# A change to a kernel

A Trainium2 kernel in raw Bass. Each change is traced through the code before it is run; then its result is given, and at the end why.

## The inputs

From the reference program:

~~~python
D_MODEL = 1024
BATCH = 1
SEQ = 256
DEPTH = 4
DEC_BATCH = 8
DEC_SEQ = 1
PAST_LEN = 1024
PAGE_SIZE = 128
N_MIXERS = 3
PLE_DIM = 256
D_FF = 4 * D_MODEL
NORM_EPS = 1e-6
CONV_W = 4
SSD_EXPAND = 2
SSD_D_INNER = SSD_EXPAND * D_MODEL
SSD_HEAD_DIM = 64
SSD_HEADS = SSD_D_INNER // SSD_HEAD_DIM
SSD_GROUPS = 8
SSD_STATE = 128
SSD_CONV_DIM = SSD_D_INNER + 2 * SSD_GROUPS * SSD_STATE
SSD_IN_DIM = SSD_D_INNER + SSD_CONV_DIM + SSD_HEADS
SSD_CHUNK = 128
MOBA_HEADS = 8
MOBA_HEAD_DIM = D_MODEL // MOBA_HEADS
MOBA_BLOCK = 256
MOBA_TOPK = 3
MOBA_QBLOCK = 8
LRU_WIDTH = D_MODEL
LRU_BLOCKS = 8
LRU_BLOCK_W = LRU_WIDTH // LRU_BLOCKS
LRU_C = 8.0
N_SSD_LAYERS = (DEPTH + 2) // 3
N_MOBA_LAYERS = (DEPTH + 1) // 3
N_LRU_LAYERS = DEPTH // 3
N_PAGES = PAST_LEN // PAGE_SIZE
N_POOL_PAGES = (DEC_BATCH * N_PAGES * 5) // 4
kernel_name = 'ssd_moba_rglru_hybrid_step'
~~~

The reference program's inputs, by name, type and shape:

~~~text
x_prompt: float32 [1, 256, 1024]
x_sample: float32 [8, 1, 1024]
state_ssd_conv: float32 [2, 8, 3, 4096]
state_ssd: float32 [2, 8, 32, 64, 128]
cache_k: float32 [1, 80, 128, 8, 128]
cache_v: float32 [1, 80, 128, 8, 128]
page_table: int32 [8, 8]
state_lru_conv: float32 [1, 8, 3, 1024]
state_lru: float32 [1, 8, 1024]
p_prompt: float32 [4, 1, 256, 256]
p_sample: float32 [4, 8, 1, 256]
norm_mix: float32 [4, 1024]
norm_mlp: float32 [4, 1024]
norm_ple: float32 [4, 1024]
norm_final: float32 [1024]
ssd_w_in: float32 [2, 1024, 6176]
ssd_conv_w: float32 [2, 4, 4096]
ssd_conv_b: float32 [2, 4096]
ssd_dt_bias: float32 [2, 32]
ssd_a_log: float32 [2, 32]
ssd_d: float32 [2, 32]
ssd_norm: float32 [2, 2048]
ssd_w_out: float32 [2, 2048, 1024]
moba_w_qkv: float32 [1, 1024, 3072]
moba_w_o: float32 [1, 1024, 1024]
lru_w_in: float32 [1, 1024, 2048]
lru_conv_w: float32 [1, 4, 1024]
lru_conv_b: float32 [1, 1024]
lru_w_a: float32 [1, 8, 128, 128]
lru_b_a: float32 [1, 8, 128]
lru_w_x: float32 [1, 8, 128, 128]
lru_b_x: float32 [1, 8, 128]
lru_lambda: float32 [1, 1024]
lru_w_out: float32 [1, 1024, 1024]
mlp_w_up: float32 [4, 1024, 4096]
mlp_w_down: float32 [4, 4096, 1024]
ple_w_proj: float32 [4, 256, 1024]
ple_w_gate: float32 [4, 1024, 1024]
~~~

## The kernel

This version passes the check below. Parts that the changes do not touch are left out, as marked.

~~~python
from contextlib import ExitStack
import concourse.bass as bass
from concourse import mybir
F32 = mybir.dt.float32
F32R = mybir.dt.float32r
I32 = mybir.dt.int32
ALU = mybir.AluOpType
ACT = mybir.ActivationFunctionType
AX = mybir.AxisListType.X
ds = bass.ds
P = 128
D = 1024
KT = D // P
SEQ = 256
NB = 8
T = SEQ + NB
# ... lines 17 to 19 left out
LAST = CW - 1 + NB
CHUNK = 256
CONVD = 4096
CT = CONVD // P
XT = 16
HEADS = 32
GROUPS = 8
PLE = 256
MH = 8
PAGES = 8
PGX = 4
# ... lines 31 to 34 left out
TILE_B = T * 4
# ... lines 36 to 52 left out
def build_trunk(nc, t_in, t_out):
# ... lines 54 to 56 left out
    with ctx:
        def sb(name, shape, dt=F32):
            return ctx.enter_context(nc.sbuf_tensor(name, shape, dt))
        def sem(name):
            return ctx.enter_context(nc.semaphore(name))
# ... lines 62 to 70 left out
        ident = sb("ident", [P, P])
        ones = sb("ones", [P, P])
        zeros = sb("zeros", [P, 64])
# ... lines 74 to 87 left out
        ptab = sb("ptab", [1, NB * PAGES], I32)
        base = (nc.sbuf_base + 31) // 32 * 32
        arena_bytes = (nc.sbuf_usable_end - base) // 32 * 32
        ctx.enter_context(nc.sbuf_tensor("arena", [P, arena_bytes // 4 - 8], F32))
        def at(name, shape, off, dt=F32):
            n = 4
            for x in shape[1:]:
                n *= x
            assert off % 32 == 0 and off + n <= arena_bytes - 32, (name, off, n, arena_bytes)
            return nc.alloc_sbuf_tensor_at(name, shape, dt, offset=base + off)
        x0 = 2 * XT * TILE_B + XT * TILE_B + 2 * 18944 + 2 * 2144
        x1 = x0 + 3 * KT * TILE_B
        def row(off, items):
            got = {}
            for name, shape, *dt in items:
                n = 4
                for x in shape[1:]:
                    n *= x
                n = (n + 31) // 32 * 32
                if off < x1 and off + n > x0:
                    off = x1
                got[name] = at(name, shape, off, *dt)
                off += n
            return got, off
        xg = at("xg", [P, KT, T], x0)
        xH = at("xH", [P, KT, T], x0 + KT * TILE_B, F32R)
        xL = at("xL", [P, KT, T], x0 + 2 * KT * TILE_B, F32R)
        A0, _ = row(0, [("xrow", [P, 2, D]), ("xrow8", [NB, D]), ("rowA", [104, P]), ("rowB", [96, P]),
                        ("rowC", [P, P]), ("rowD", [P, P]), ("rowE", [64, P])])
        Z, o1 = row(0, [("zs", [P, XT, T]), ("xbc", [P, CT, T])])
        grp, o2 = row(o1, [(f"{n}{b}", s) for b in range(2) for n, s in (
            ("stg", [P, 3, SEQ]), ("sel", [HEADS, 4, P]), ("cbm", [P, 3 * P]), ("xd", [P, 2, 4, 64]),
            ("xde", [P, 2, 4, 64]), ("btm", [P, 2, P]), ("seg", [P, 4, 3 * P]), ("stout", [P, 2, P]))])
        assert o2 + 2 * 2144 == x0
        stt = at("stt", [P, NB, XT * P], x1 - NB * XT * P * 4)
        stx = [stt[:, NB - 1 - n, :].rearrange("p (i c) -> p i c", i=XT) for n in range(NB)]
        bcr, _ = row(2 * XT * TILE_B, [("bcH", [NB, 2 * D], F32R), ("bcL", [NB, 2 * D], F32R)])
        otm, _ = row(XT * TILE_B, [(f"out{b}", [P, XT, P]) for b in range(2)])
        cst, _ = row(o1, [("cst", [NB * 3, CONVD])])
        orow, _ = row(0, [("orow", [LAST, CONVD])])
        cprod, _ = row(o1 + 16384, [("cprod", [P, CT, NB, 3])])
        ysp, o4 = row(o1, [("yH", [P, XT, T], F32R), ("yL", [P, XT, T], F32R)])
        ysq, _ = row(XT * TILE_B, [("ysq", [P, XT, T])])
        gnb, _ = row(2 * XT * TILE_B, [("grs", [GROUPS, T])])
        S, o5 = row(max(o2, o4), [("T0", [P, 2, 268]), ("T1", [P, 2, 268]), ("rawlast", [P, CT, LAST]),
                                     ("spre", [P, CT, NB])])
        cstT, _ = row(o5, [("stT", [P, CT, NB * 3])])
        hv2, _ = row(o5, [("acum", [HEADS, SEQ]), ("vals", [HEADS, 17]), ("hv", [P, XT, 17]),
                          ("tm", [P, 6, HEADS]), ("xdts", [P, XT, NB]), ("ys", [P, XT, NB]),
                          ("ysb0", [P, XT]), ("ysb1", [P, XT]), ("selS0", [NB, P], F32R), ("selS1", [NB, P], F32R), ("bvec", [HEADS, 2])])
        hv3, _ = row(o5 - 4 * CT * NB, [("dx", [P, XT, NB])])
        hv_, _ = row(o1 + 33024, [("wdt", [P, KT, HEADS]), ("R", [HEADS, XT, 17]), ("dt", [HEADS, T]), ("dA", [HEADS, T])])
        dte_, _ = row(o1 + 22784, [("dte", [HEADS, SEQ])])
        xth, _ = row(o1 + 24576, [(f"xth{b}", [P, 4, T]) for b in range(2)])
        spl, _ = row(o1 + 16384, [(f"sp{k}", [HEADS, T]) for k in range(6)])
        M, m1 = row(0, [("qkv", [P, 3 * MH, T]), ("att", [P, KT, T]), ("rowS", [NB, 3, D])])
        pg, m2 = row(m1, [(f"pg{j}", [P, MH, P]) for j in range(PAGES)])
# ... lines 145 to 158 stand in the diff
                        ("hs", [P, KT, T]), ("a2", [P, KT, T]), ("lcst", [NB * 3, D]), ("lst", [NB, D]), ("lstT", [P, KT, NB * 3]),
                        ("lh0", [P, KT, NB]), ("lspre", [P, KT, NB]), ("lrow", [LAST, D]), ("hrow", [9, D]),
                        ("lpr", [P, KT, NB, 3])])
        ml, m0 = row(0, [("aH", [P, 32, T], F32R), ("aL", [P, 32, T], F32R)])
        pin, m0b = row(m0, [("pH", [P, KT, T], F32R), ("pL", [P, KT, T], F32R)])
        mrl, _ = row(m0, [(f"{n}{b}", [P, 2, T]) for b in range(2) for n in ("rl", "ac")])
        mpl, _ = row(m0b, [("wp", [P, 2, D]), ("prow", [P, 2, PLE]), ("prow8", [NB, PLE]),
                     ("pT", [P, 2, T]), ("t1", [P, 2, T])])
        ml.update(mrl)
        ml.update(mpl)
        aH, aL = ml["aH"], ml["aL"]
        ao, _ = row(0, [("oH", [P, KT, T], F32R), ("oL", [P, KT, T], F32R)])
        lo_, _ = row(2 * KT * TILE_B + KT * 268 * 4, [("oH", [P, KT, T], F32R)])
        lo2, _ = row(4 * KT * TILE_B + KT * 268 * 4, [("oL", [P, KT, T], F32R)])
        fin, _ = row(0, [("yfin", [P, KT, T]), ("yrow", [P, 2, D]), ("yrow8", [NB, D])])
        G = [ctx.enter_context(nc.psum_tensor(f"G{p}", [P, 2, 512], F32)) for p in range(2)]
        A = [ctx.enter_context(nc.psum_tensor(f"A{p}", [P, 2, 512], F32)) for p in range(2)]
        bank = [A[0][:, 0, :], A[0][:, 1, :], A[1][:, 0, :], A[1][:, 1, :],
                G[0][:, 0, :], G[0][:, 1, :], G[1][:, 0, :], G[1][:, 1, :]]
        kv_bank, score_bank, pt_bank, out_bank = bank[4:8]
# ... lines 179 to 208 left out
        s_yz, s_ysq, s_gv, s_gs, s_yn, s_yh, s_mixh, s_mixl = (
            sem("s_yz"), sem("s_ysq"), sem("s_gv"), sem("s_gs"), sem("s_yn"), sem("s_yh"), sem("s_mixh"), sem("s_mixl"))
# ... lines 211 to 216 left out
        s_mpT, s_mpt, s_mo, s_moe = sem("s_mpT"), sem("s_mpt"), sem("s_mo"), sem("s_moe")
        s_kst = [sem(f"s_kst{b}") for b in range(2)]
        s_tab = sem("s_tab")
        s_pg = [sem(f"s_pg{j}") for j in range(PAGES)]
        s_px = [sem(f"s_px{k}") for k in range(PGX)]
# ... lines 222 to 225 left out
        s_att, s_pr = sem("s_att"), sem("s_pr")
        s_vd, s_vo, s_vt = sem("s_vd"), sem("s_vo"), sem("s_vt")
# ... lines 228 to 261 left out
        def skewed(eng, n, front, back, mid=lambda g, b: None):
# ... lines 263 to 284 left out
        def _(sp):
            def loads(st, first=0, last=None):
                w = weights(st)
                def body(it):
                    for u in range(unroll_of(st)):
# ... lines 290 to 293 left out
                        if st["kq"] == 1:
                            cols, kq = r * CHUNK, 0
                        else:
                            cols, kq = (it * (unroll_of(st) // st["kq"]) + u // st["kq"]) * CHUNK, u % st["kq"]
# ... lines 298 to 307 left out
            for i in range(DEPTH):
# ... lines 309 to 338 left out
                elif i == 1:
# ... lines 340 to 346 left out
                    for hh in range(MH):
                        b = hh % 2
                        sp.wait_ge(s_msc, hh + 1)
                        sp.dma_start(kp[hh], mh[f"kvt{b}"][:, 0:2]).then_inc(s_kst[b], 16)
                        sp.dma_start(vp[hh], mh[f"kvt{b}"][:, 2:4]).then_inc(s_kst[b], 16)
# ... lines 352 to 365 left out
                if i == 1:
                    for b in range(2):
                        sp.wait_ge(s_kst[b], 32 * MH // 2)
# ... lines 369 to 377 left out
        def _(pe):
            mm = nc.tensor.matmul
            def tr(out, in_, k):
                return nc.tensor.transpose(out, in_, ident[0:k, 0:k])
            def norm_sum(n):
                pe.wait_ge(s_ssq, n + 1)
                mm(bank[0][:, 0:T], ones[:], ssq[:, 0, :], start=True, stop=False)
                mm(bank[0][:, 0:T], ones[:], ssq[:, 1, :], start=False, stop=True).then_inc(s_var, 1)
# ... lines 386 to 429 left out
            tr(bank[2][:, 256:320], A0["rowE"][:], 64).then_inc(s_tp0, 1)
            pe.wait_ge(s_init, 1)
            def ssd(i, q):
                def conv_state(it, u):
                    if is_first(it) and u == 1:
                        pe.wait_ge(s_wdt, 16 * (q + 1))
                        for k in range(KT):
                            t_ = mm(bank[1][0:HEADS, 0:T], hv_["wdt"][:, k, :], xg[:, k, :], start=(k == 0), stop=(k == KT - 1))
                        t_.then_inc(s_dtp, 1)
# ... lines 439 to 441 left out
                    for k in range(CT):
                        t_ = tr(bank[2 + k // 16][:, (k % 16) * 24:(k % 16 + 1) * 24],
                                cst["cst"][:, k * P:(k + 1) * P], 24)
                    t_.then_inc(s_cT, 1)
# ... lines 446 to 455 left out
                def front(g, b):
                    pe.wait_ge(s_stg, g + 1 + GROUPS * q)
                    if not (isinstance(g, int) and g == 0):
                        pe.wait_ge(s_xd, g + GROUPS * q)
                    else:
                        pe.wait_ge(s_dt7, q + 1)
                    stg = grp[f"stg{b}"]
                    for c in range(2):
                        for t in range(2):
                            tr(bank[0][:, (2 * c + t) * P:(2 * c + t + 1) * P], stg[:, t, c * P:(c + 1) * P], P)
                        tr(bank[1][:, c * P:(c + 1) * P], stg[:, 2, c * P:(c + 1) * P], P)
                    xc = Z["xbc"]
                    cg = xc[:, ds(g + 24, 1), 0:SEQ].rearrange("p o t -> p (o t)")
                    mm(bank[2][:, 0:SEQ], stg[:, 2, 0:P], cg, start=True, stop=True)
                    mm(bank[2][:, SEQ:3 * P], stg[:, 2, P:SEQ],
                       xc[:, ds(g + 24, 1), P:SEQ].rearrange("p o t -> p (o t)"), start=True, stop=True).then_inc(s_tp, 1)
                    pe.wait_ge(s_sel, g + 1 + GROUPS * q)
                    if not (isinstance(g, int) and g == 0):
                        pe.wait_ge(s_seg, g + GROUPS * q)
                    for r in range(4):
                        t_ = mm(G[0][:, r // 2, (r % 2) * SEQ:(r % 2 + 1) * SEQ], grp[f"sel{b}"][:, r, :], hv2["acum"][:],
                                start=True, stop=True)
                    t_.then_inc(s_ar, 1)
                def back(g, b):
                    pe.wait_ge(s_M, g + 1 + GROUPS * q)
                    pe.wait_ge(s_M2, g + 1 + GROUPS * q)
                    pe.wait_ge(s_xde, g + 1 + GROUPS * q)
                    if not (isinstance(g, int) and g == 0):
                        pe.wait_ge(s_yev, g + GROUPS * q)
                    w, xd, xde = grp[f"seg{b}"], grp[f"xd{b}"], grp[f"xde{b}"]
                    for r in range(4):
                        o = G[1][64 * (r % 2):64 * (r % 2) + 64, r // 2, 0:SEQ]
                        mm(o, xd[:, 0, r, :], w[:, r, 0:SEQ], start=True, stop=False)
                        mm(G[1][64 * (r % 2):64 * (r % 2) + 64, r // 2, P:SEQ], xd[:, 1, r, :], w[:, r, SEQ:3 * P],
                           start=False, stop=True)
                    for t in range(2):
                        for c in range(2):
                            t_ = mm(G[1][:, t, SEQ:3 * P], xde[:, c, 2 * t:2 * t + 2, :].rearrange("s r p -> s (r p)"),
                                    grp[f"btm{b}"][:, c, :], start=(c == 0), stop=(c == 1), skip_group_check=True)
                    t_.then_inc(s_back, 1)
                skewed(nc.tensor, GROUPS, front, back)
                pe.wait_ge(s_yev, GROUPS * (q + 1))
                for k in range(16):
                    t_ = tr(bank[k // 4][0:NB, (k % 4) * P:(k % 4 + 1) * P], Z["xbc"][:, XT + k, SEQ:T], P)
                t_.then_inc(s_brT, 1)
                pe.wait_ge(s_brE, q + 1)
                with nc.tensor.Fori(0, NB // 2) as it:
                    for b in range(2):
                        pe.wait_ge(s_ssel, it * 2 + (b + 1 + NB * q))
                        pe.wait_ge(s_ot, it * 2 + (b + (NB + 2) * q + 1))
                        for c in range(4):
                            if c == 2:
                                pe.wait_ge(s_bcf, it * 2 + (b + (NB + 2) * q + 1))
                            mm(bank[4 * b + c], hv2[f"selS{b}"][:], bcr["bcH"][:, c * 512:(c + 1) * 512], start=True, stop=False)
                            t_ = mm(bank[4 * b + c], hv2[f"selS{b}"][:], bcr["bcL"][:, c * 512:(c + 1) * 512],
                                    start=False, stop=True)
                            if c == 1:
                                t_.then_inc(s_bb, 1)
                        t_.then_inc(s_bc, 1)
                for g in range(GROUPS):
                    pe.wait_ge(s_yss, GROUPS * q + g + 1)
                    t_ = mm(bank[0][0:GROUPS, 0:T], gsel[:, g, :], ysq["ysq"][:, 2 * g, :], start=(g == 0), stop=(g == GROUPS - 1))
                t_.then_inc(s_gv, 1)
                pe.wait_ge(s_grow, q + 1)
                pe.wait_ge(s_gs, q + 1)
                for g in range(GROUPS):
                    if g >= 4:
                        pe.wait_ge(s_yn, GROUPS * q + g - 3)
                    mm(bank[g % 4][:, 0:T], grow[:, g * P:(g + 1) * P], gnb["grs"][:], start=True, stop=True).then_inc(s_gb, 1)
                def conv_rows(it, u):
# ... lines 526 to 529 left out
                    for k in range(16):
                        t_ = tr(bank[k // 4][0:LAST, (k % 4) * P:(k % 4 + 1) * P], S["rawlast"][:, 16 * (u - 1) + k, :], P)
                        if k % 4 == 3:
                            t_.then_inc(s_orT, 1)
                project(stage[i, "ssd_out"], ysp["yH"], ysp["yL"], after=conv_rows, pairs=mix_count(i) - GROUPS)
            def moba():
                project(stage[1, "qkv"], xH, xL, norm=3)
                qkv, S_ = M["qkv"], slice(SEQ, T)
                pe.wait_ge(s_ev, stage[1, "qkv"]["c0"] + 12)
                for j, dst in enumerate((A[0], A[1], G[0])):
                    for hh in range(MH):
                        t_ = tr(dst[0:NB, hh // 4, (hh % 4) * P:(hh % 4 + 1) * P], qkv[:, 8 * j + hh, S_], P)
                    t_.then_inc(s_rowT, 1)
                for n in range(NB):
                    if n < 2:
                        pe.wait_ge(s_row, n + 1)
                    else:
                        pe.wait_ge(s_kd, PAGES * (n - 1))
                    for c in range(2):
                        t_ = mm(A[n % 2][:, c, :], ident[0:NB, n:n + 1].to_broadcast([NB, P]),
                                M["rowS"][:, 0, c * 512:(c + 1) * 512], start=True, stop=True)
                    t_.then_inc(s_qbc, 1)
                pe.wait_ge(s_kall, 1)
                for j in range(PAGES):
                    tr(A[0][0:64, j // 4, (j % 4) * P:(j % 4 + 1) * P], ms["sS"][:, j, :], P)
                mm(bank[3][0:64, 0:1], ms["qk"][:].rearrange("p b h -> p (b h)"), ones[:, 0:1],
                   start=True, stop=True).then_inc(s_sT, 1)
                pe.wait_ge(s_sP, 1)
                for j in range(PAGES):
                    tr(bank[2][:, j * 64:(j + 1) * 64], ms["sR"][:, j * P:(j + 1) * P], 64)
                mm(bank[3][:, 0:64], ones[0:64, :], ms["dg"][:], start=True, stop=True).then_inc(s_sPT, 1)
                def front(hh):
                    if hh == 0:
                        pe.wait_ge(s_row, 3)
                    else:
                        pe.wait_ge(s_msc, hh)
                    for j in range(4):
# ... lines 567 to 622 stand in the diff
                def states(it, u):
                    if not (is_first(it) and u == 3):
                        return
                    pe.wait_ge(s_lld, 16 * 4)
                    for k in range(KT):
                        tr(bank[2][:, k * 24:(k + 1) * 24], L["lcst"][:, k * P:(k + 1) * P], 24)
                    for k in range(KT):
                        t_ = tr(bank[2][:, 192 + k * 8:200 + k * 8], L["lst"][:, k * P:(k + 1) * P], 8)
                    t_.then_inc(s_lT, 1)
                def gates(n):
# ... lines 633 to 637 left out
                    mm(A[n % 2][:, 0, 0:T], L["wax"][:, n, :], L["xc"][:, n, :], start=True, stop=True)
                    mm(A[n % 2][:, 1, 0:T], L["wax"][:, 8 + n, :], L["xc"][:, n, :], start=True, stop=True).then_inc(s_lg, 1)
# ... lines 640 to 647 left out
                def rows(it, u):
# ... lines 649 to 651 left out
                    for k in range(KT):
                        tr(A[0][0:LAST, k // 4, (k % 4) * P:(k % 4 + 1) * P], L["XR"][:, k, 256:256 + LAST], P)
                    for k in range(KT):
                        t_ = tr(A[1][0:9, k // 4, (k % 4) * P:(k % 4 + 1) * P], L["hs"][:, k, 255:T], P)
                    t_.then_inc(s_loT, 1)
                pe.wait_ge(s_mixl, mix_count(2))
                project(stage[2, "lru_out"], lo_["oH"], lo2["oL"], after=rows)
            def mlp_ple(i):
# ... lines 660 to 662 left out
                for k in range(2):
                    for c in range(2):
                        tr(A[0][:, k, c * P:(c + 1) * P], ml["prow"][:, c, k * P:(k + 1) * P], P)
                    t_ = tr(A[0][:, k, SEQ:T], ml["prow8"][:, k * P:(k + 1) * P], NB)
                t_.then_inc(s_pT, 1)
# ... lines 668 to 672 left out
                def proj(u):
# ... lines 674 to 677 left out
                    for m in range(2):
                        for k in range(2):
                            t_ = mm(A[(u + 1) % 2][:, m, 0:T], ml["wp"][:, k, (2 * u + m) * P:(2 * u + m + 1) * P],
                                    ml["pT"][:, k, :], start=(k == 0), stop=(k == 1))
                    t_.then_inc(s_pj, 1)
# ... lines 683 to 689 left out
            for i in range(DEPTH):
                if i in SSD_LAYERS:
                    ssd(i, i // 3)
                elif i == 1:
# ... lines 694 to 699 left out
            for k in range(KT):
                pe.wait_ge(s_fin, k + 1)
                for c in range(2):
                    tr(G[c][:, k // 4, (k % 4) * P:(k % 4 + 1) * P], fin["yfin"][:, k, c * P:(c + 1) * P], P)
                t_ = tr(A[1][0:NB, k // 4, (k % 4) * P:(k % 4 + 1) * P], fin["yfin"][:, k, SEQ:T], P)
            t_.then_inc(s_finT, 1)
        @block.scalar
        def _(act):
            fn = nc.scalar.activation
            def split(st, it, u):
# ... lines 710 to 716 left out
                fn(whi[u % 2][:], raw[(u + 2) % 4][:], ACT.Copy).then_inc(s_hi, 1)
# ... lines 718 to 731 left out
            def high(n, r):
# ... lines 733 to 735 left out
                fn(split_input(n)[0][:, ds(r * 2, 2), :], xg[:, ds(r * 2, 2), :], ACT.Copy).then_inc(s_xh, 1)
# ... lines 737 to 772 left out
            for u in range(2):
                act.wait_ge(s_raw[u], 16)
                fn(whi[u][:], raw[u][:], ACT.Copy).then_inc(s_hi, 1)
            for r in range(4):
                high(0, r)
            def ssd(i, q):
                xbc, zs, seq = Z["xbc"], Z["zs"], slice(0, SEQ)
                c0 = stage[i, "xbc"]["c0"]
                def tap(r, u):
# ... lines 782 to 787 left out
                    fn(S["rawlast"][:, ds(r * 2, 2), :], S[f"T{u % 2}"][:, :, SEQ:SEQ + LAST], ACT.Copy).then_inc(s_last, 1)
# ... lines 789 to 818 left out
                def stage_in(g, b):
# ... lines 820 to 822 left out
                    fn(grp[f"stg{b}"][:, 0:2, :], xbc[:, ds(g * 2, 2), seq], ACT.Copy)
                    fn(grp[f"stg{b}"][:, 2, :], xbc[:, ds(g + XT, 1), seq].rearrange("p o t -> p (o t)"), ACT.Copy).then_inc(s_stg, 1)
                    fn(grp[f"sel{b}"][:], ident[0:HEADS, ds(g * 4, 4)].unsqueeze(2).to_broadcast([HEADS, 4, P]), ACT.Copy).then_inc(s_sel, 1)
# ... lines 826 to 841 left out
                for a in range(2):
                    fn(bcr["bcH"][:, a * D:(a + 1) * D], A[a][0:NB].rearrange("b a n -> b (a n)"), ACT.Copy).then_inc(s_brH, 1)
                def decayed(n):
                    for t in range(XT):
                        blk = stt[:, ds(n * -1 + (NB - 1), 1), t * P:(t + 1) * P].rearrange("p o n -> p (o n)")
                        f = fn(blk, blk, ACT.Copy, scale=hv2["hv"][:, t, ds(n + 8, 1)])
# ... lines 848 to 860 left out
                with nc.scalar.Fori(0, GROUPS) as g:
                    act.wait_ge(s_yn, g + (GROUPS * q + 1))
                    fn(ysp["yH"][:, ds(g * 2, 2), :], zs[:, ds(g * 2, 2), :], ACT.Copy).then_inc(s_yh, 1)
                def conv_rows(it, u):
                    if is_first(it) and u in (1, 2):
                        for k in range(4):
                            act.wait_ge(s_orT, 8 * q + 4 * (u - 1) + k + 1)
                            half = slice((4 * u + k - 4) * 512, (4 * u + k - 3) * 512)
                            fn(orow["orow"][:, half], bank[k][0:LAST, :], ACT.Copy).then_inc(s_orE, 1)
                splits_out(stage[i, "ssd_out"], 3 * i + 1, after=conv_rows)
            def moba():
                splits(stage[1, "qkv"], norm=3)
                for j, src in enumerate((A[0], A[1], G[0])):
                    act.wait_ge(s_rowT, j + 1)
                    fn(M["rowS"][:, j, :], src[0:NB].rearrange("b a n -> b (a n)"), ACT.Copy).then_inc(s_row, 1)
                with nc.scalar.Fori(0, NB // 2) as it:
                    for b in range(2):
                        for j in range(PAGES):
                            act.wait_ge(s_km, it * 16 + (8 * b + j + 1))
                            for hh in range(4):
                                f = fn(pg[f"pg{j}"][:, hh, :], pg[f"pg{j}"][:, hh, :], ACT.Copy, accum_out=ms[f"sq{b}"][:, j, hh:hh + 1])
                            f.then_inc(s_ka, 1)
                act.wait_ge(s_sR, 1)
                fn(ms["sR"][:, 0:1025], ms["sR"][:, 0:1025], ACT.Exp, scale=SCALE, bias=ms["gsc"][:, 2:3],
                   accum_out=ms["gsc"][:, 3:4]).then_inc(s_sE, 1)
                def weigh(hh):
                    act.wait_ge(s_msc, hh + 1)
                    b = hh % 2
                    sc, nm, rs = mh[f"sc{b}"], mh[f"nm{b}"], mh[f"rs{b}"]
                    fn(sc[:, 0:P], sc[:, 0:P], ACT.Exp, scale=SCALE, bias=nm[:, 0:1], accum_out=rs[:, 0:1])
                    fn(sc[:, P:3 * P], sc[:, P:3 * P], ACT.Exp, scale=SCALE, bias=nm[:, 1:2], accum_out=rs[:, 1:2]).then_inc(s_mex, 1)
                def turned(hh):
                    act.wait_ge(s_mpT, hh + 1)
                    if hh >= 2:
# ... lines 895 to 915 stand in the diff
                XR, xc, thr, la = L["XR"], L["xc"], L["thr"], L["la"]
                def gate_tanh(k):
                    act.wait_ge(s_lg, k + 1)
                    fn(thr[:, k, :], A[k % 2][:, 0, 0:T], ACT.Tanh, scale=0.5, bias=lsp["bah"][:, k:k + 1])
                    fn(L["thi"][:, k, :], A[k % 2][:, 1, 0:T], ACT.Tanh, scale=0.5, bias=lsp["bxh"][:, k:k + 1]).then_inc(s_lth, 1)
                for u in range(4):
                    split(st, 0, u)
                    if u == 0:
                        root(6)
                    if u:
                        act.wait_ge(s_lgl, u)
                        fn(L["a2"][:, 2 * u - 2:2 * u, :], L["a2"][:, 2 * u - 2:2 * u, :], ACT.Tanh, scale=GELU_A).then_inc(s_lgt, 1)
                halves = (slice(0, 4), slice(4, 8))
# ... lines 929 to 950 left out
                for n, s4 in enumerate(halves):
                    act.wait_ge(s_lv, n + 1)
                    fn(thr[:, s4], thr[:, s4], ACT.Sqrt).then_inc(s_lsq, 1)
                for n, s4 in enumerate(halves):
                    act.wait_ge(s_ly, n + 1)
                    fn(lo_["oH"][:, s4], xc[:, s4], ACT.Copy).then_inc(s_mixh, 1)
                split(st, 1, 3)
                def rows(it, u):
# ... lines 959 to 961 left out
                    fn(L["lrow"][:], A[0][0:LAST].rearrange("p a n -> p (a n)"), ACT.Copy).then_inc(s_loE, 1)
                    fn(L["hrow"][:], A[1][0:9].rearrange("p a n -> p (a n)"), ACT.Copy).then_inc(s_loE, 1)
# ... lines 964 to 1000 left out
            for i in range(DEPTH):
                if i in SSD_LAYERS:
                    ssd(i, i // 3)
                elif i == 1:
# ... lines 1005 to 1011 left out
            fn(fin["yrow8"][:], A[1][0:NB].rearrange("p a b -> p (a b)"), ACT.Copy).then_inc(s_finE, 1)
        @block.gpsimd
        def _(pool):
# ... lines 1015 to 1048 left out
            def ssd(i, q):
# ... lines 1050 to 1073 left out
                def group(g, b):
# ... lines 1075 to 1083 left out
                    gp.tensor_tensor(seg, seg, grp[f"cbm{b}"][:].unsqueeze(1).to_broadcast([P, 4 - DH, 3 * P]), ALU.mult).then_inc(s_M2, 1)
# ... lines 1085 to 1089 left out
                def selector(n, b):
                    if not (isinstance(n, int) and n < 2):
                        pool.wait_ge(s_bc, n + (NB * q - 1))
                    gp.tensor_copy(hv2[f"selS{b}"][:], ident[0:NB, ds(n, 1)].to_broadcast([NB, P])).then_inc(s_ssel, 1)
# ... lines 1094 to 1106 left out
                gp.tensor_copy(grow.rearrange("p (g c) -> p g c", g=GROUPS),
                               ident[0:GROUPS, 0:GROUPS].unsqueeze(2).to_broadcast([GROUPS, GROUPS, P])).then_inc(s_grow, 1)
            def moba():
# ... lines 1110 to 1115 left out
                def key_page(n, j):
                    if not (isinstance(n, int) and n == 0):
                        pool.wait_ge(s_kd, n * PAGES + (j - 7))
                        pool.wait_ge(s_ka, n * PAGES + (j - 7))
                    page(t_in["cache_k"], n * PAGES + j, pg[f"pg{j}"], s_pg[j])
                def value_page(turn, s):
                    if isinstance(turn, int) and turn == 0:
                        if s >= PGX:
                            pool.wait_ge(s_kd, PAGES * (NB - 1) + s - PGX + 1)
                            pool.wait_ge(s_ka, PAGES * (NB - 1) + s - PGX + 1)
                    else:
                        pool.wait_ge(s_vd, turn * RING + (s - RING + 1))
# ... lines 1128 to 1182 left out
        def _(dve):
# ... lines 1184 to 1304 left out
            def ssd(i, q):
# ... lines 1306 to 1308 left out
                def sample_conv():
# ... lines 1310 to 1320 left out
                    V.tensor_tensor(S["spre"][:], S["spre"][:], colE[:, q * CT:(q + 1) * CT].unsqueeze(2).to_broadcast([P, CT, NB]), ALU.add).then_inc(s_cE, 1)
# ... lines 1322 to 1363 left out
                V.tensor_tensor_scan(acum[:], ones[0:HEADS, 0:1].to_broadcast([HEADS, SEQ]), dA[:, seq], 0.0, ALU.mult, ALU.add).then_inc(s_dt3, 1)
# ... lines 1365 to 1368 left out
                V.tensor_tensor(hv_["R"][:], vals[:].unsqueeze(1).to_broadcast([HEADS, XT, 17]),
                                pairsel[:].unsqueeze(2).to_broadcast([HEADS, XT, 17]), ALU.mult).then_inc(s_dt5, 1)
# ... lines 1371 to 1392 left out
                def front(g, b):
                    dve.wait_ge(s_tp, g + (GROUPS * q + 1))
                    if not (isinstance(g, int) and g < 2):
                        dve.wait_ge(s_back, g + (GROUPS * q - 1))
                    xd, btm, cbm, seg = (grp[f"{n}{b}"] for n in ("xd", "btm", "cbm", "seg"))
                    for c in range(2):
                        V.tensor_tensor(xd[:, c], bank[0][:, c * SEQ:(c + 1) * SEQ].rearrange("s (r p) -> s r p", p=64),
                                        tm[:, c, ds(g * 4, 4)].unsqueeze(2).to_broadcast([P, 4, 64]), ALU.mult)
                    if not (isinstance(g, int) and g < 2):
                        dve.wait_ge(s_xde, g + (GROUPS * q - 1))
                    V.tensor_copy(btm[:], bank[1][:, 0:SEQ].rearrange("s (c n) -> s c n", c=2))
                    V.tensor_tensor(cbm[:], bank[2][:, 0:3 * P], tri[:], ALU.mult).then_inc(s_xd, 1)
                    dve.wait_ge(s_ar, g + (GROUPS * q + 1))
                    for r in range(4):
                        at_ = G[0][:, r // 2, (r % 2) * SEQ:(r % 2 + 1) * SEQ]
                        V.tensor_scalar(seg[:, r, 0:SEQ], at_, tm[:, 2, ds(g * 4 + r, 1)], 0.0, ALU.subtract, ALU.min)
                        f = V.tensor_scalar(seg[:, r, SEQ:3 * P], at_[:, P:SEQ], tm[:, 3, ds(g * 4 + r, 1)], 0.0, ALU.subtract, ALU.min)
                    f.then_inc(s_seg, 1)
# ... lines 1411 to 1414 left out
                def back(g, b):
                    dve.wait_ge(s_back, g + (GROUPS * q + 1))
                    y = S[f"T{b}"]
                    for t in range(2):
                        V.scalar_tensor_tensor(y[:, t, seq], xbc[:, ds(g * 2 + t, 1), seq].rearrange("p o t -> p (o t)"),
                                               hv[:, ds(g * 2 + t, 1), 16:17].rearrange("p o v -> p (o v)"), G[1][:, t, seq], ALU.mult, ALU.add)
                    dve.drain()
                    if not (isinstance(g, int) and g < 2):
                        dve.wait_ge(s_sto[b], g * 8 + (8 * GROUPS * q - 8 * b))
                    zz = zs[:, ds(g * 2, 2), seq]
                    V.scalar_tensor_tensor(zz, y[:, :, seq], 0.5, zz, ALU.mult, ALU.mult)
                    V.tensor_copy(grp[f"stout{b}"][:], G[1][:, :, SEQ:3 * P]).then_inc(s_yev, 1)
                skewed(V, GROUPS, front, back, mid)
# ... lines 1428 to 1430 left out
                for a in range(2):
                    dve.wait_ge(s_brH, 2 * q + a + 1)
                    f = V.tensor_tensor(bcr["bcL"][:, a * D:(a + 1) * D], A[a][0:NB].rearrange("b a n -> b (a n)"),
# ... lines 1434 to 1437 left out
                V.tensor_tensor(dx[:], xs, hv[:, :, 16:17].to_broadcast([P, XT, NB]), ALU.mult)
                dve.drain().then_inc(s_bcf, 2)
                dve.nop().then_inc(s_ot, 2)
                def outer(n):
                    bb = (A[0], G[0])[n % 2]
                    dve.wait_ge(s_bb, n + NB * q + 1)
                    V.tensor_tensor(otm[f"out{n % 2}"][:].rearrange("p (g e) n -> p g e n", e=2),
                                    bb[:].rearrange("p a (g n) -> p (a g) n", n=P).unsqueeze(2).to_broadcast([P, GROUPS, 2, P]),
                                    xdts[:, :, n].rearrange("p (g e) -> p g e", e=2).unsqueeze(3).to_broadcast([P, GROUPS, 2, P]),
                                    ALU.mult).then_inc(s_ot, 1)
                def contract(n):
                    cc, ysb = (A[1], G[1])[n % 2], hv2[f"ysb{n % 2}"]
                    dve.wait_ge(s_bc, n + NB * q + 1)
                    dve.wait_ge(s_hn, n + NB * q + 1)
                    for t in range(XT):
                        w = slice((t // 2 % 4) * P, (t // 2 % 4) * P + P)
# ... lines 1454 to 1480 left out
                        f = V.scalar_tensor_tensor(zs[:, 2 * g + t, :], zs[:, 2 * g + t, :], colB[:, c:c + 1],
                                                   bank[g % 4][:, 0:T], ALU.mult, ALU.mult)
                    f.then_inc(s_yn, 1)
                    if g:
                        yn_low(g - 1)
                yn_low(GROUPS - 1)
                evacs_out(stage[i, "ssd_out"], add_h, 3 * i + 1)
            def moba():
                qkv, att = M["qkv"], M["att"]
                def qkv_out(r, p):
# ... lines 1491 to 1497 stand in the diff
                        n = it * 2 + b
                        dve.wait_ge(s_qbc, n + 1)
                        for j in range(PAGES):
                            dve.wait_ge(s_pg[j], n * 16 + 16)
                            V.tensor_tensor(pg[f"pg{j}"][:, 0:4, :], pg[f"pg{j}"][:, 0:4, :],
                                            A[b][:, 0, :].rearrange("p (h d) -> p h d", h=4), ALU.mult).then_inc(s_km, 1)
                            for hh in range(4, MH):
                                f = V.tensor_tensor_reduce(pg[f"pg{j}"][:, hh, :], pg[f"pg{j}"][:, hh, :], A[b][:, hh // 4, (hh % 4) * P:(hh % 4 + 1) * P],
                                                           1.0, 0.0, ALU.mult, ALU.add, ms[f"sq{b}"][:, j, hh:hh + 1])
                            f.then_inc(s_kd, 1)
                        dve.drain()
                        dve.wait_ge(s_ka, n * PAGES + PAGES)
                        V.tensor_copy(ms["sS"][:, :, ds(n * 8, 8)], ms[f"sq{b}"][:])
                dve.drain().then_inc(s_kall, 1)
                sR, gs, geq, gsc = ms["sR"], ms["gsum"], ms["geq"], ms["gsc"]
                dve.wait_ge(s_sT, 1)
                V.tensor_copy(sR[:, 0:1024], A[0][0:64].rearrange("p a n -> p (a n)"))
                V.tensor_copy(sR[:, 1024:1025], bank[3][0:64, 0:1])
                dve.drain()
                blocks = sR[:, 0:1024].rearrange("p (n k) -> p n k", n=BLOCKS)
                V.tensor_reduce(gs[:], blocks, AX, ALU.add)
                dve.drain()
                V.tensor_reduce(gsc[:, 0:1], gs[:], AX, ALU.min)
# ... lines 1521 to 1523 left out
                V.tensor_reduce(gsc[:, 1:2], geq[:], AX, ALU.max)
                dve.drain()
                V.tensor_scalar(geq[:], geq[:], gsc[:, 1:2], -BIG, ALU.is_equal, ALU.mult)
                dve.drain()
                V.tensor_tensor(blocks, blocks, geq[:].unsqueeze(2).to_broadcast([64, BLOCKS, 256]), ALU.add)
                dve.drain()
                V.tensor_reduce(gsc[:, 4:5], sR[:, 0:1025], AX, ALU.max)
                dve.drain()
                V.tensor_scalar(gsc[:, 2:3], gsc[:, 4:5], -SCALE, None, ALU.mult).then_inc(s_sR, 1)
                dve.wait_ge(s_sE, 1)
                V.reciprocal(gsc[:, 5:6], gsc[:, 3:4])
                dve.drain()
                V.tensor_scalar(sR[:, 0:1025], sR[:, 0:1025], gsc[:, 5:6], None, ALU.mult)
# ... lines 1537 to 1543 stand in the diff
                V.tensor_tensor(ov, qkv[:, 16:24, S_].rearrange("p h b -> p b h"), ms["bco"][:].rearrange("p (b h) -> p b h", h=MH), ALU.mult)
                def scores(hh):
                    dve.wait_ge(s_mtp, hh + 1)
                    b = hh % 2
                    if hh >= 2:
                        dve.wait_ge(s_mo, hh - 1)
                        dve.wait_ge(s_kst[b], 16 * hh - 16 * b)
                    sc, mx, nm = mh[f"sc{b}"], mh[f"mx{b}"], mh[f"nm{b}"]
                    V.tensor_copy(mh[f"kvt{b}"][:], kv_bank.rearrange("p (j d) -> p j d", j=4))
                    V.tensor_tensor(sc[:], score_bank[:, 0:3 * P], amask[:], ALU.add)
                    dve.drain()
                    V.tensor_reduce(mx[:, 0:1], sc[:, 0:P], AX, ALU.max)
                    V.tensor_reduce(mx[:, 1:2], sc[:, P:3 * P], AX, ALU.max)
                    dve.drain()
                    V.tensor_scalar(nm[:], mx[:], -SCALE, None, ALU.mult).then_inc(s_msc, 1)
                def shares(hh):
                    dve.wait_ge(s_mex, hh + 1)
                    b = hh % 2
                    sc, rs, ri = mh[f"sc{b}"], mh[f"rs{b}"], mh[f"ri{b}"]
                    V.reciprocal(ri[:], rs[:])
                    dve.drain()
                    V.tensor_scalar(sc[:, 0:P], sc[:, 0:P], ri[:, 0:1], None, ALU.mult)
                    V.tensor_scalar(sc[:, P:3 * P], sc[:, P:3 * P], ri[:, 1:2], None, ALU.mult).then_inc(s_mP, 1)
                def head_out(hh):
                    dve.wait_ge(s_mo, hh + 1)
                    V.tensor_copy(att[:, hh, 0:SEQ], out_bank[:, 0:SEQ]).then_inc(s_moe, 1)
                scores(0)
                shares(0)
                for hh in range(MH):
                    if hh + 1 < MH:
                        scores(hh + 1)
                        shares(hh + 1)
                    head_out(hh)
                dve.drain().then_inc(s_att, 1)
                for b in range(2):
# ... lines 1579 to 1587 stand in the diff
                evacs_out(stage[1, "wo"], add_h, 4)
            def lru():
                st = stage[2, "lru_in"]
                XR, xc, la, Gt, ga = L["XR"], L["xc"], L["la"], L["Gt"], L["a2"]
                def gelu_in(u):
                    pair = slice(2 * u, 2 * u + 2)
                    V.tensor_tensor(ga[:, pair], Gt[:, pair], Gt[:, pair], ALU.mult)
                    dve.drain()
                    V.tensor_scalar(ga[:, pair], ga[:, pair], GELU_B, 1.0, ALU.mult, ALU.add)
                    dve.drain()
                    V.tensor_tensor(ga[:, pair], ga[:, pair], Gt[:, pair], ALU.mult).then_inc(s_lgl, 1)
                def gelu_out(u):
                    pair = slice(2 * u, 2 * u + 2)
                    dve.wait_ge(s_lgt, u + 1)
                    V.scalar_tensor_tensor(Gt[:, pair], ga[:, pair], 1.0, Gt[:, pair], ALU.add, ALU.mult)
                def sample_conv():
# ... lines 1604 to 1607 left out
                    for k in range(3):
                        V.tensor_tensor(L["lpr"][:, :, :, k], L["lstT"][:].rearrange("p t (b k) -> p t b k", k=3)[:, :, :, k],
                                        colB[:, k * KT:(k + 1) * KT].unsqueeze(2).to_broadcast([P, KT, NB]), ALU.mult)
                    dve.drain()
                    V.tensor_reduce(L["lspre"][:], L["lpr"][:], AX, ALU.add)
                    dve.drain()
                    V.tensor_tensor(L["lspre"][:], L["lspre"][:], colB[:, 32:40].unsqueeze(2).to_broadcast([P, KT, NB]), ALU.add)
# ... lines 1615 to 1626 left out
                halves = (slice(0, 4), slice(4, 8))
# ... lines 1628 to 1654 left out
                for n, s4 in enumerate(halves):
# ... lines 1656 to 1658 left out
                def low_half(n):
                    dve.wait_ge(s_mixh, 2 + n + 1)
                    V.tensor_tensor(lo2["oL"][:, halves[n]], xc[:, halves[n]], lo_["oH"][:, halves[n]].bitcast(F32), ALU.subtract)
                for n, s4 in enumerate(halves):
# ... lines 1663 to 1688 left out
            def mlp_ple(i):
# ... lines 1690 to 1697 left out
                V.tensor_copy(ml["pT"][:], A[0][:, :, 0:T]).then_inc(s_pTe, 1)
# ... lines 1699 to 1706 left out
                for r in range(4):
# ... lines 1708 to 1714 left out
                    V.scalar_tensor_tensor(t1[:], t1[:], 1.0, A[(r + 1) % 2][:, :, 0:T], ALU.add, ALU.mult).then_inc(s_pje, 1)
# ... lines 1716 to 1759 left out
    for name, shape in OUTPUTS:
# ... lines 1761 to 1764 left out
~~~

## The check

Each version is built for the chip and then run in the instruction-level simulator with its race detector on. The run must end, and the outputs must be finite and agree with the reference within bounds. A version can fail by a data race, a semaphore race, a deadlock, NaN or inf, wrong values, a read of memory that it has not written, or a refusal by the build. The simulator fills memory that was never written with NaN and refuses most reads of bytes that still belong to an earlier tile.

## Change 1, to the kernel above

~~~diff
--- before.py
+++ after.py
@@ -145,14 +145,16 @@
         mh, m3 = row(m2, [(f"{n}{b}", s) for b in range(2) for n, s in (
             ("kvt", [P, 4, P]), ("sc", [P, 3 * P]), ("pt", [P, 3 * P]),
             ("mx", [P, 2]), ("nm", [P, 2]), ("rs", [P, 2]), ("ri", [P, 2]))])
-        ms, m4 = row(m3, [("sS", [P, PAGES, 64]), ("pT8", [P, PAGES, 64]), ("sR", [64, 1056]),
+        ms, m4 = row(x1, [("sR", [64, 1056]),
                           ("qk", [P, NB, MH]), ("gsum", [64, BLOCKS]), ("geq", [64, BLOCKS]),
                           ("gsc", [64, 8]), ("bco", [P, 64]),
                           ("sq0", [P, PAGES, MH]), ("sq1", [P, PAGES, MH])])
-        for name, shape, off in (("dg", [64, 64], 0), ("ov", [P, 64], 256), ("headsel", [P, MH], 512)):
+        ms["sS"] = at("sS", [P, PAGES, 64], m3)
+        for name, shape, off in (("dg", [64, 64], 0), ("ov", [P, 64], 256), ("headsel", [P, 4, MH], 512)):
             ms[name] = at(name, shape, x0 + 4 * MH * P * (PGX + 2) + off)
         pgx = [at(f"pgx{k}", [P, MH, P], x0 + 4 * MH * P * k) for k in range(PGX)]
-        vO = [at(f"vO{b}", [P, MH, P], x0 + 4 * MH * P * (PGX + b)) for b in range(2)]
+        pm = at("pm", [P, PAGES, NB, 4 * MH], x0 + 4 * MH * P * PGX)
+        vO = [at("vO0", [P, MH, P], x1), at("vO1", [P, MH, P], x0)]
         ring = pgx + [pg[f"pg{j}"] for j in range(PAGES)]
         L, l1 = row(0, [("Gt", [P, KT, T]), ("XR", [P, KT, 268]), ("xc", [P, KT, T]), ("thr", [P, KT, T]),
                         ("thi", [P, KT, T]), ("la", [P, KT, T]), ("wax", [P, 16, P]),
@@ -567,56 +569,56 @@
                         tr(kv_bank[:, j * P:(j + 1) * P], qkv[:, 8 + 8 * (j // 2) + hh, (j % 2) * P:(j % 2 + 1) * P], P)
                     mm(score_bank[:, 0:P], qkv[:, hh, 0:P], qkv[:, 8 + hh, 0:P], start=True, stop=True)
                     mm(score_bank[:, P:3 * P], qkv[:, hh, P:SEQ], qkv[:, 8 + hh, 0:SEQ], start=True, stop=True).then_inc(s_mtp, 1)
-                def back(hh):
-                    b = hh % 2
+                def weights_T(hh):
                     pe.wait_ge(s_mP, hh + 1)
                     if hh:
                         pe.wait_ge(s_mpt, hh)
                     for j in range(3):
-                        t_ = tr(pt_bank[:, j * P:(j + 1) * P], mh[f"sc{b}"][:, j * P:(j + 1) * P], P)
+                        t_ = tr(pt_bank[:, j * P:(j + 1) * P], mh[f"sc{hh % 2}"][:, j * P:(j + 1) * P], P)
                     t_.then_inc(s_mpT, 1)
+                def head_sum(hh):
+                    b = hh % 2
                     pe.wait_ge(s_mpt, hh + 1)
                     if hh:
                         pe.wait_ge(s_moe, hh)
                     mm(out_bank[:, 0:SEQ], mh[f"kvt{b}"][:, 2, :], mh[f"pt{b}"][:, 0:SEQ], start=True, stop=False)
                     mm(out_bank[:, P:SEQ], mh[f"kvt{b}"][:, 3, :], mh[f"pt{b}"][:, SEQ:3 * P],
                        start=False, stop=True).then_inc(s_mo, 1)
-                def values(n):
-                    if n >= 2:
-                        pe.wait_ge(s_vo, n - 1)
-                    for j in range(PAGES):
-                        t, c = n * PAGES + j, j % 4
+                def quad(i):
+                    n, half = i // 8, i // 2
+                    if i % 2 == 0:
+                        pe.wait_ge(s_pr, half + 1 if n == 0 else NB + 1)
+                    for c in range(4):
+                        t = 4 * i + c
                         s, turn = t % RING, t // RING
                         if s < PGX:
                             pe.wait_ge(s_px[s], 16 * (turn + 1))
                         else:
                             pe.wait_ge(s_pg[s - PGX], 16 * (NB + turn + 1))
                         for e in range(2):
-                            t_ = mm(A[n % 2][32 * c:32 * c + MH, e, :], ms["pT8"][:, j, n * MH:(n + 1) * MH],
+                            t_ = mm(A[n][32 * c:32 * c + 32, e, :], pm[:, t % PAGES, half, :],
                                     ring[s][:, 4 * e:4 * e + 4, :].rearrange("p h d -> p (h d)"),
-                                    start=(j < 4), stop=(j >= 4), skip_group_check=True)
+                                    start=(i % 8 == 0), stop=(i % 8 == 7), skip_group_check=True)
                         t_.then_inc(s_vd, 1)
                 def gather(n):
                     pe.wait_ge(s_vo, n + 1)
-                    pe.wait_ge(s_moe, min(n + 1, MH))
                     for hh in range(MH):
-                        t_ = mm(out_bank[:, SEQ + n * MH + hh:SEQ + n * MH + hh + 1], vO[n % 2][:, hh, :], ms["headsel"][:, hh:hh + 1],
-                                start=True, stop=True)
+                        t_ = mm(A[0][:, n, 4 * hh:4 * hh + 4], vO[n][:, hh, :], ms["headsel"][:, :, hh], start=True, stop=True)
                     t_.then_inc(s_vt, 1)
-                pe.wait_ge(s_pr, 1)
-                for b in range(2):
-                    for e in range(2):
-                        mm(A[b][:, e, :], zeros[:, 0:1].to_broadcast([P, P]), ms["pT8"][:].rearrange("p j c -> p (j c)"),
-                           start=True, stop=True)
                 front(0)
-                for n in range(NB):
-                    values(n)
-                    if n + 1 < MH:
-                        front(n + 1)
-                    if n:
-                        gather(n - 1)
-                    back(n)
-                gather(NB - 1)
+                for i in range(2 * NB):
+                    h = i // 2
+                    if i % 2:
+                        if h + 1 < MH:
+                            front(h + 1)
+                        weights_T(h)
+                    elif h:
+                        head_sum(h - 1)
+                    if i == 11:
+                        gather(0)
+                    quad(i)
+                head_sum(MH - 1)
+                gather(1)
                 pe.wait_ge(s_mixl, mix_count(1))
                 project(stage[1, "wo"], ao["oH"], ao["oL"])
             def lru():
@@ -895,21 +897,20 @@
                         act.wait_ge(s_mo, hh - 1)
                     fn(mh[f"pt{hh % 2}"][:], pt_bank[:, 0:3 * P], ACT.Copy).then_inc(s_mpt, 1)
                 def summed(n):
-                    act.wait_ge(s_vd, PAGES * (n + 1))
-                    if n >= 2:
-                        act.wait_ge(s_vt, n - 1)
-                    fn(vO[n % 2][:].rearrange("p h d -> p (h d)"), A[n % 2][:].rearrange("p a n -> p (a n)"), ACT.Copy).then_inc(s_vo, 1)
+                    act.wait_ge(s_vd, 4 * PAGES * (n + 1))
+                    fn(vO[n][:].rearrange("p h d -> p (h d)"), A[n][:].rearrange("p a n -> p (a n)"), ACT.Copy).then_inc(s_vo, 1)
                 weigh(0)
-                for n in range(NB):
-                    if n + 1 < MH:
-                        weigh(n + 1)
-                    if n:
-                        summed(n - 1)
-                    turned(n)
-                summed(NB - 1)
-                for part, cols in enumerate((slice(0, SEQ), slice(SEQ, T))):
-                    act.wait_ge(s_att, part + 1)
-                    fn(ao["oH"][:, :, cols], M["att"][:, :, cols], ACT.Copy).then_inc(s_mixh, 1)
+                for hh in range(MH):
+                    if hh == 4:
+                        summed(0)
+                    turned(hh)
+                    if hh + 1 < MH:
+                        weigh(hh + 1)
+                act.wait_ge(s_att, 1)
+                fn(ao["oH"][:, :, 0:SEQ], M["att"][:, :, 0:SEQ], ACT.Copy).then_inc(s_mixh, 1)
+                summed(1)
+                act.wait_ge(s_att, 2)
+                fn(ao["oH"][:, :, SEQ:T], M["att"][:, :, SEQ:T], ACT.Copy).then_inc(s_mixh, 1)
                 splits_out(stage[1, "wo"], 4)
             def lru():
                 st = stage[2, "lru_in"]
@@ -1491,7 +1492,8 @@
                     V.tensor_tensor(qkv[:, ds(r * 2, 2), :], G[p][:, :, 0:T], bc(rstd[:], 2), ALU.mult).then_inc(s_ev, 1)
                 evacs(stage[1, "qkv"], None, qkv_out, norm=3)
                 S_ = slice(SEQ, T)
-                V.tensor_reduce(ms["headsel"][:], ident[:].rearrange("p (c r) -> p r c", c=4)[:, 0:MH, :], AX, ALU.add)
+                V.tensor_reduce(ms["headsel"][:].rearrange("p m h -> p (m h)"), ident[:].rearrange("p (c r) -> p r c", c=4), AX, ALU.add)
+                V.memset(pm[:], 0.0)
                 V.tensor_tensor(ms["qk"][:], qkv[:, 0:8, S_].rearrange("p h b -> p b h"), qkv[:, 8:16, S_].rearrange("p h b -> p b h"), ALU.mult)
                 with V.Fori(0, NB // 2) as it:
                     for b in range(2):
@@ -1537,7 +1539,9 @@
                 dve.drain()
                 V.tensor_scalar(ms["dg"][:], ident[0:64, 0:64], sR[:, 1024:1025], None, ALU.mult).then_inc(s_sP, 1)
                 dve.wait_ge(s_sPT, 1)
-                V.tensor_copy(ms["pT8"][:], bank[2].rearrange("p (j c) -> p j c", j=PAGES))
+                for n in range(NB):
+                    V.tensor_copy(pm[:, :, n, MH * (n % 4):MH * (n % 4) + MH],
+                                  bank[2].rearrange("p (j c) -> p j c", j=PAGES)[:, :, n * MH:(n + 1) * MH]).then_inc(s_pr, 1)
                 V.tensor_copy(ms["bco"][:], bank[3][:, 0:64]).then_inc(s_pr, 1)
                 dve.drain()
                 ov = ms["ov"][:].rearrange("p (b h) -> p b h", h=MH)
@@ -1579,9 +1583,9 @@
                     dve.wait_ge(s_kst[b], 16 * MH)
                 dve.wait_ge(s_mixh, 1)
                 V.tensor_tensor(ao["oL"][:, :, 0:SEQ], att[:, :, 0:SEQ], ao["oH"][:, :, 0:SEQ].bitcast(F32), ALU.subtract)
-                dve.wait_ge(s_vt, NB)
-                V.tensor_tensor(att[:, :, S_].rearrange("p h b -> p b h"), out_bank[:, SEQ:SEQ + 64].rearrange("p (b h) -> p b h", h=MH),
-                                ov, ALU.add)
+                dve.wait_ge(s_vt, 2)
+                V.tensor_tensor(att[:, :, S_].rearrange("p h (n m) -> p n h m", n=2), A[0][:, :, 0:4 * MH].rearrange("p n (h m) -> p n h m", m=4),
+                                ms["ov"][:].rearrange("p (n m h) -> p n h m", n=2, m=4), ALU.add)
                 dve.drain().then_inc(s_att, 1)
                 dve.wait_ge(s_mixh, 2)
                 V.tensor_tensor(ao["oL"][:, :, S_], att[:, :, S_], ao["oH"][:, :, S_].bitcast(F32), ALU.subtract).then_inc(s_mixl, 1)
~~~

### Trace

1. The diff, hunk by hunk.
 - Layout: `pT8` goes; `sR` and the small tiles start at `x1`; `sS` is placed at `m3`; `headsel` becomes [P,4,8]; `pm` [P,8,8,32] is new; `vO0` moves to `x1` and `vO1` to `x0`.
 - PE: `values` becomes `quad`, `back` splits into `weights_T` and `head_sum`, `gather` runs twice into `A[0]`, and the zeroing matmuls go. Touches `s_pr`, `s_vd`, `s_vo`, `s_vt`, `s_moe`.
 - ACT: two `summed` calls, a new order with `turned` and `weigh`, and `summed(1)` between the two `oH` copies.
 - DVE, first part: a wider `headsel` reduce and a memset of `pm`.
 - DVE, second part: eight copies into `pm`, each incrementing `s_pr`.
 - DVE, third part: the wait `s_vt` 2 and a final add from `A[0]`.

2. Addresses. `TILE_B` = 1056, so x0 = 50688+37888+4288 = 92864 and x1 = x0+25344 = 118208. `pgx` fills x0..x0+16384. `pm` is 8·8·32·4 = 8192 B, ending at x0+24576. `dg` starts at 24576, `ov` at 24832 and `headsel` at 25088, with 128 B, ending at 25216 < 25344. m1 = 25344+8448+12288 = 46080; m2 = 78848; `mh` takes 2·5248, so m3 = 89344. `sS` ends at 91392 < x0. The `x1` part shrinks by 2048 B. No accidental overlap here.

3. Does the early memset of `pm` hit bytes still read? It covers the tail of `xH` and most of `xL`, which feed the qkv projection. The memset stands after `evacs(stage[1, "qkv"], ...)` on DVE. Evacuating the last pair needs the last qkv matmul, and PE matmuls complete in program order. The body of `evacs` is left out; the old `headsel` write into `xL`'s tail rested on the same point. Slot loads go only to `pgx` and `pg`. Closed.

4. `vO0` occupies x1..x1+4096, on top of `sR` (4224 B). The last users of `sR` are PE's transposes before `s_sPT`, plus the DVE read `sR[:, 1024:1025]`, at byte 4096 and outside `vO0`. `summed(0)` waits `s_vd` 32, from matmuls later on PE that also waited on `s_pr`, incremented after DVE's `sR` work. `qk` starts at x1+4224, clear of `vO0`.

5. `vO1` lies on `pgx0`. Slot 0 holds t = 0, 12, 24, 36, 48, 60. `summed(1)` waits `s_vd` 4·8·2 = 64, after the matmuls of t = 60 and of t = 63; PE had waited on the load itself. No slot-0 load follows t = 60. Could something fill `xg` before `gather(1)` ends? The `wo` projection follows `gather(1)` on PE and waits for `s_mixl`, which follows DVE's wait `s_vt` 2. Any DMA lines for that region are left out.

6. Contents of `pm`. The memset zeroes all of it; copy n writes columns 8(n%4)..+8 of sample n, shape [P,8,8] on both sides. n = 0 gives columns 0..8, n = 5 gives 8..16, n = 7 gives 24..32. Earlier drains separate the memset from the copies. `quad(0)` reads `pm[:, 0..3, 0, :]` after `s_pr` 1; quad 6 waits 4; quad 8 waits 9, which is eight copies plus `bco`. Every read is of written bytes.

7. PSUM of the quads. `A[0]` takes i = 0..7, `A[1]` i = 8..15. At i%8 = 0 each c writes quadrant c with start, once per bank e. The Trainium skill's PSUM page limits `first_mm` to the bank × the 32-partition quadrants written, so four starts in one bank do not disturb each other. Each output names all 32 partitions of its quadrant, so the removed zeroing is not needed. Stop falls at i%8 = 7. Rows are 32c+8m+h; other samples' columns are zeros times finite pages. `A[1]` is bank[2] and bank[3], read by DVE for `pm` and `bco`; the wait of 9 keeps quad 8 off both. `A[0]` was read into `sR` before `s_sP`.

8. `gather`. `headsel[p, m, h]` is 1 where p%32 = 8m+h, since the reduce over c of `(c r)` gives 32 values of r. The product `vO[n][:, hh, :]` by [P,4] gives [128,4]: the sum over c for each m, in columns 4hh..4hh+4 of bank n of `A[0]`. `gather(0)` waits `s_vo` 1, after ACT read both banks. Eight starts in one bank clear only bits, and nothing accumulates afterwards. `gather(1)` writes bank 1 after `s_vo` 2. No engine reads `A[0]` meanwhile, because DVE waits `s_vt` 2.

9. The final add. `att` is viewed as n h m (2,8,4), PSUM `(h m)` as n h m, and `ov` `(n m h)` as n h m, where `(n m)` is sample b = 4n+m. All shapes agree. There is one PSUM input and three free dims, as `outer` in the kernel also uses. ov was written before the score loop, with drains between.

10. Deadlock by hand, first trips. PE: front(0), quad 0, then front(1) after `s_msc` 1, and weights_T(0) after `s_mP` 1 from weigh(0) and shares(0). ACT: turned(0), weigh(1). DVE: scores(1) after `s_mtp` 2, shares(1) after `s_mex` 2, then head_out(0) needing `s_mo` 1. PE i = 2: head_sum(0) after `s_mpt` 1. i = 3: front(2) after `s_msc` 2 and weights_T(1) after `s_mP` 2. No cycle.

11. Middle. ACT at hh = 4 stops in `summed(0)` for `s_vd` 32. Quad 7 needs front(4) (`s_msc` 4) and weights_T(3) (`s_mP` 4, from weigh(3)), all earlier on ACT. `gather(0)` at i = 11 needs `s_vo` 1. weights_T(5) before it needs weigh(5), after turned(4), whose `s_mpT` 5 comes at i = 9. `summed(0)` precedes both. Closed.

12. End. i = 15 does weights_T(7) and quad 15; then head_sum(7) gives `s_mo` 8, DVE head_out(7), `s_att` 1. ACT copies `oH`, runs summed(1), PE runs gather(1) giving `s_vt` 2, DVE adds, `s_att` 2. DVE's earlier wait `s_mixh` 1 is met before summed(1). Closed. The pool's ring wait `turn * RING + (s - RING + 1)` still meets one `s_vd` increment per page in t order, 64 in total.

13. Reuse of head buffers. `pt[b]` is rewritten by turned(hh) after `s_mo` hh-1; `kvt[b]` and `sc[b]` by scores(hh) after the same count; `pt_bank` after `s_mpt` hh; `out_bank` after `s_moe` hh. Removing the `s_moe` wait from `gather` is sound, because `gather` no longer writes `out_bank`. front(0) no longer follows a wait on `s_pr`, but writes only G[0], released by `s_row` 3.

14. Nothing found breaks. The riskiest new access is `vO1` over ring slot 0, closed by `act.wait_ge(s_vd, 4 * PAGES * (n + 1))`; `A[1]` against DVE's bank reads is closed by the wait of `NB + 1`. What remains is the left-out release of the `x0` region. The forecast is that the version passes.

Verdict before the run: it passes the check (chance of passing: 87 in 100).

### Result

The version passed the check. It also gave the right result on a Trainium2 chip.

## Why change 1 passed

A near version failed with a data race:

~~~text
RaceCondition: Single-core race (core 0)
WRITE(pgx0_157) without proper synchronization with prior op WRITE(vO0_162) which is Activation instruction #686, but this WRITE is only synchronized with Activation instructions through #680. The current op is SDMA packets on SWDGE queue 0 (qPoolDynamic) engines 0,1,2,3,4,5,6,7,8,9,10,11,12,13,14,15 (#106 on engine 0).
Prior Instruction I-11682 : ACT Activation wait:S[s_vd]>=32 out=[dt.float32@vO0_162_set:[[1024, 128], [1, 1024]]] in=[dt.float32@A0_set:[[1024, 128], [1, 1024]], 0, 1, 0] func=ActivationFunctionType.Copy  update:S[s_vo]++1
[cut]
~~~

From that version to this one:

~~~diff
--- before.py
+++ after.py
@@ -146,13 +146,14 @@
             ("kvt", [P, 4, P]), ("sc", [P, 3 * P]), ("pt", [P, 3 * P]),
             ("mx", [P, 2]), ("nm", [P, 2]), ("rs", [P, 2]), ("ri", [P, 2]))])
-        ms, m4 = row(m3, [("sS", [P, PAGES, 64]), ("vO0b", [P, PAGES, 64]), ("sR", [64, 1056]),
+        ms, m4 = row(x1, [("sR", [64, 1056]),
                           ("qk", [P, NB, MH]), ("gsum", [64, BLOCKS]), ("geq", [64, BLOCKS]),
                           ("gsc", [64, 8]), ("bco", [P, 64]),
                           ("sq0", [P, PAGES, MH]), ("sq1", [P, PAGES, MH])])
+        ms["sS"] = at("sS", [P, PAGES, 64], m3)
         for name, shape, off in (("dg", [64, 64], 0), ("ov", [P, 64], 256), ("headsel", [P, 4, MH], 512)):
             ms[name] = at(name, shape, x0 + 4 * MH * P * (PGX + 2) + off)
         pgx = [at(f"pgx{k}", [P, MH, P], x0 + 4 * MH * P * k) for k in range(PGX)]
         pm = at("pm", [P, PAGES, NB, 4 * MH], x0 + 4 * MH * P * PGX)
-        vO = [at("vO0", [P, MH, P], m3), at("vO1", [P, MH, P], x0)]
+        vO = [at("vO0", [P, MH, P], x1), at("vO1", [P, MH, P], x0)]
         ring = pgx + [pg[f"pg{j}"] for j in range(PAGES)]
         L, l1 = row(0, [("Gt", [P, KT, T]), ("XR", [P, KT, 268]), ("xc", [P, KT, T]), ("thr", [P, KT, T]),
~~~

The riskiest point is where the 4096-byte `vO0` goes. ACT writes it at `s_vd` 32, while the page ring is still turning. Pool refills slot 0 (`pgx0`, starting at `x0`) under `pool.wait_ge(s_vd, turn * RING + (s - RING + 1))`. That wait tracks PE's use of the pages. Neither it nor any printed Pool line waits on `s_vo` or `s_vt`.

The near version had `at("vO0", [P, MH, P], m3)`. With m3 = 89344 the tile ended at 93440, which is 576 bytes past x0 = 92864 and so inside `pgx0`. Its filler `vO0b` reserved nothing contiguous: `row` would move it to `x1`, because 91392 + 2048 passes `x0`. The message names `WRITE(pgx0_157)` against ACT's `WRITE(vO0_162)` with `wait:S[s_vd]>=32`, which is this pair. The load is likely page 36, released at `s_vd` 25, before `gather(0)` has to read `vO0`.

Here `at("vO0", [P, MH, P], x1)` covers 118208 to 122304, past the last ring slot. It replaces only `sR` data that is already consumed. `vO1` may stay on `pgx0`, because `summed(1)` waits for `s_vd` 64 and page 60 is slot 0's last. The deciding rule, that overlapping writes by an engine and a DMA need proper synchronization, comes from the message; the addresses come from the code.

The trace in hindsight. The forecast was right. Steps 2 and 4 decided it: they put `vO0` at `x1`, clear of the ring, and showed `sR` dead before `summed(0)`. Step 5 closed `vO1` with pages 0, 12, 24, 36, 48, 60 and a wait of 64. The trace called `vO1` the riskiest access; the near run shows that `vO0`, written in mid-ring, was the tighter one. Step 3 rested on the left-out body of `evacs`, and step 5 left open which DMAs refill the `x0` region. The simulator pass settles both for this version in the simulator, and the right result on the chip agrees.

To carry over. When a tile is moved beside or onto a ring of DMA buffers, add up its end in bytes, and for any slot it overlaps check that the remaining loads either are finished or wait for the tile's writer and reader. A filler entry does not reserve adjacent space if the allocator can jump a gap.
